# A change to a kernel

A Trainium2 kernel in raw Bass. Each change is traced through the code before it is run; then its result is given, and at the end why.

## The inputs

From the reference program:

~~~python
D_MODEL = 1024
BATCH = 1
SEQ = 512
DEPTH = 2
HEAD_DIM = 64
FOX_HEADS = 8
NSA_HEADS = 8
NSA_KV_HEADS = 2
NSA_GROUP = NSA_HEADS // NSA_KV_HEADS
CMP_BLOCK = 32
CMP_STRIDE = 16
CMP_HIDDEN = 4 * HEAD_DIM
SEL_BLOCK = 64
SEL_TOPK = 16
WINDOW = 512
Q_BLOCK = 128
ROPE_THETA = 500000.0
ROPE_DIM = HEAD_DIM // 4
D_FF = 4 * D_MODEL
RMS_EPS = 1e-6
FORGET_BIAS_INIT = 3.0
FORCE_SCORE = 1e6
NEG_BIG = -1e30
FOX_W = FOX_HEADS * HEAD_DIM
NSA_W = NSA_HEADS * HEAD_DIM
KV_W = NSA_KV_HEADS * HEAD_DIM
SPLITS = (FOX_W, FOX_W, FOX_W, FOX_HEADS, NSA_W, 6 * KV_W, 3 * NSA_HEADS, D_MODEL, D_MODEL)
D_IN = sum(SPLITS)
GRID_W = 64
ROPE_THETA_2 = 10000.0
EPS = 1e-6
PLE_DIM = 256
MLA_HEADS = 8
MLA_Q_LORA = 256
MLA_KV_LORA = 128
MLA_NOPE = 64
MLA_ROPE = 32
MLA_V = 64
GLA_HEADS = 4
GLA_DK = 64
GLA_DV = 128
GLA_GATE_RANK = 16
GLA_GATE_NORM = 16.0
GLA_CHUNK = 64
GQA_HEADS = 16
GQA_KV_HEADS = 4
GQA_HEAD_DIM = 64
N_EXPERTS = 16
EC_CAPACITY_FACTOR = 2
EXPERT_FF = 1024
def setup_inputs(seed=0):
    out = dict(first_inputs(seed))
    for name, value in second_inputs(seed + 1).items():
        if name != "x":
            out[name + "_2"] = value
    return out
def setup_inputs(seed=0):
    import zlib
    import numpy as np
    out = dict(_drawn_inputs(seed))
    spreads = {}
    factors = {'norm_mix': 5.205,
     'b_forget': 3.276,
     'cmp_pos': 8.0,
     'cmp_b1': 8.0,
     'cmp_b2': 6.051,
     'norm_mlp': 3.282,
     'mla_q_norm_2': 8.0,
     'mla_kv_norm_2': 8.0,
     'gla_gate_b_fwd_2': 8.0,
     'gla_gate_w_bwd_2': 3.178,
     'gla_gate_b_bwd_2': 8.0,
     'gla_norm_2': 8.0,
     'gqa_q_norm_2': 8.0,
     'gqa_k_norm_2': 8.0,
     'ple_gate_b_2': 8.0}
    for name, (base, spread) in spreads.items():
        noise = np.random.default_rng([zlib.crc32(name.encode()), seed]).standard_normal(out[name].shape)
        drawn = base * np.exp(spread * noise) if base else spread * noise
        out[name] = __import__('jax').numpy.asarray(drawn.astype(out[name].dtype))
    for name, factor in factors.items():
        out[name] = (out[name] * factor).astype(out[name].dtype)
    return out
~~~

## The kernel

This version passes the check below. Parts that the changes do not touch are left out, as marked.

~~~python
from contextlib import ExitStack, contextmanager
import itertools
import numpy as np
import concourse.bass as bass
from concourse import mybir
F32 = mybir.dt.float32
F32R = mybir.dt.float32r
U32 = mybir.dt.uint32
ALU = mybir.AluOpType
ACT = mybir.ActivationFunctionType
AX = mybir.AxisListType
P = 128
T = 512
TT = T // P
# ... lines 15 to 18 left out
RING = 4
# ... lines 20 to 71 left out
    bank = SEMS.banks[SEMS.now]
# ... lines 73 to 94 left out
class Ring:
    def __init__(self, nc, ctx):
        self.slots = ctx.enter_context(sbuf(nc, "w_ring", [P, RING, SLOT], F32))
        self.sets = [[ctx.enter_context(nc.semaphore(f"w_ready{a}{s}")) for s in range(RING)] for a in range(2)]
# ... lines 99 to 101 left out
    def prefetch(self, eng, tiles, n=RING):
        for s, t in enumerate(tiles[:n]):
            for dst, src in t.load(self.slot(s, t.kc, t.n)):
                eng.dma_start(dst, src).then_inc(self.sets[self.now][s], 16)
# ... lines 106 to 122 left out
def gemm(nc, label, ps, ring, tiles, pre=0, nxt=(), lead=None, also=(), side=None, banks=NB, kept=None):
    rms = lead.rms if lead else None
    n_w = sum(t.kc > 0 for t in tiles)
    ready = ring.sets[ring.now] if n_w else ()
    ring.now ^= n_w > 0
    with ExitStack() as ctx:
# ... lines 129 to 134 left out
        def home(n):
            return whole.index(n) % SPLITS
        def last_in_home(n):
            return whole[whole.index(n) - SPLITS] if whole.index(n) >= SPLITS else None
# ... lines 139 to 144 left out
        landed, per_slot = [], [0] * RING
        for n, t in enumerate(tiles[:n_w]):
            per_slot[n % RING] += 16 * len(t.load(ring.slot(n, t.kc, t.n)))
            landed.append(per_slot[n % RING])
# ... lines 149 to 159 left out
        bank = [k % banks if o.bank is None else o.bank for k, o in enumerate(outs)]
        before = [max((j for j in range(k) if bank[j] == bank[k] and (outs[j].a or outs[j].v)), default=None) for k in range(len(outs))]
        names = "out_done hi_done split evac_a evac_v chain_a chain_v also flipped lead_hi lead_done"
        with stage(nc, label, f"{names} {side.names}" if side else names, clear=ready) as (block, s):
            s.update(done_a=done_a, done_v=done_v)
            @block.sync
            def _(sp):
# ... lines 167 to 185 left out
                for j, t in enumerate(nxt[:RING]):
# ... lines 187 to 189 left out
                    for dst, src in t.load(ring.slot(j, t.kc, t.n)):
                        sp.dma_start(dst, src).then_inc(ring.sets[ring.now][j], 16)
# ... lines 192 to 194 left out
            def _(pe):
# ... lines 196 to 201 left out
                for n, t in enumerate(tiles):
# ... lines 203 to 207 left out
                    for o in outs_of[n]:
# ... lines 209 to 228 left out
                        for j, (lhsT, rhs) in enumerate(o.mm):
                            if k == 0 and n_w and j % 3 == 0 and j // 3 in cuts[:-1]:
                                pe.wait_ge(s.split, cuts.index(j // 3) + 1)
# ... lines 232 to 237 left out
            def _(act):
                chain = Chain(act, s.chain_a)
                def split(n):
                    if n >= n_w:
                        return
                    act.wait_ge(ready[n % RING], landed[n])
# ... lines 244 to 294 left out
                        dve.tensor_tensor(marks.lo[:, m:m + 1], ring.slots[:, n % RING, 0:1], marks.hi[:, m:m + 1].bitcast(F32), ALU.subtract).then_inc(s.split, 1)
                        return
                    used = tiles[n].kc * tiles[n].n
                    at = homes[home(n)]
                    dve.tensor_tensor(at.lo[:, 0:used], ring.slots[:, n % RING, 0:used], at.hi[:, 0:used].bitcast(F32), ALU.subtract).then_inc(s.split, 1)
                def flipped_lo(j0, j1):
                    for j in range(j0, j1):
                        dve.wait_ge(s.lead_hi, j + 1)
                        dve.scalar_tensor_tensor(lead.dst.lo[:, j, :], ps[:, j, :], rms.gain[:, j:j + 1] if rms else 1.0,
                                                 lead.dst.hi[:, j, :].bitcast(F32), ALU.mult, ALU.subtract).then_inc(s.lead_done, 1)
                split(0)
                if lead:
                    flipped_lo(first if n_w and parts > 1 else 0, lead.n)
                if side and LEAD in side.dve:
                    side.dve[LEAD](dve, s)
                for n in range(len(tiles)):
                    for m in ahead_of(n):
                        split(m)
                    for k in range(last[n] - len(outs_of[n]), last[n]):
                        o = outs[k]
                        if side and k in side.dve:
                            side.dve[k](dve, s)
                        if o.v:
                            if o.a:
                                dve.wait_ge(s.evac_a, done_a[k])
                            else:
                                dve.wait_ge(s.out_done, k + 1)
                            o.v(dve, ps[0:o.rows, bank[k], 0:o.cols], Names(chain=chain, s=s, k=k, done_a=done_a, done_v=done_v)).then_inc(s.evac_v, 1)
                if side and len(outs) in side.dve:
                    side.dve[len(outs)](dve, s)
            if side:
                @block.gpsimd
                def _(pool):
                    side.pool(pool, s)
def fm(w, acts, c0, rows, ks, **evac):
    return out(rows, T, [m for j, k in enumerate(ks) for m in products(w[:, j, c0:c0 + rows], acts[:, k, :])], **evac)
def tm(w, acts, i, c0, cols, ks, **evac):
    return out(P, cols, [m for j, k in enumerate(ks) for m in products(acts[:, k, i * P:(i + 1) * P], w[:, j, c0:c0 + cols])], **evac)
def to(dst, eng, scale=1.0, func=ACT.Copy):
    if eng == "A":
        return dict(a=lambda e, p, st: e.activation(dst, p, func, scale=scale))
    return dict(v=lambda e, p, st: e.tensor_scalar(dst, p, scale, None, ALU.mult))
def split_into(nc, label, jobs):
    with stage(nc, label, "hi_done done") as (block, s):
        @block.scalar
        def _(act):
            for src, dst, scale in jobs:
                act.activation(dst.hi, src, ACT.Copy, scale=1.0 if scale is None else scale).then_inc(s.hi_done, 1)
        @block.vector
        def _(dve):
            for n, (src, dst, scale) in enumerate(jobs):
                dve.wait_ge(s.hi_done, n + 1)
                if scale is None:
                    ins = dve.tensor_tensor(dst.lo, src, dst.hi.bitcast(F32), ALU.subtract)
                else:
                    ins = dve.scalar_tensor_tensor(dst.lo, src, scale, dst.hi.bitcast(F32), ALU.mult, ALU.subtract)
                ins.then_inc(s.done, 1)
def flip_into(nc, label, ps, C, jobs):
    with stage(nc, label, "flipped evac_a evac_v") as (block, s):
        @block.tensor
        def _(pe):
            for n, (src, _) in enumerate(jobs):
                if n >= NB:
                    pe.wait_ge(s.evac_v if n % 2 else s.evac_a, (n - NB) // 2 + 1)
                for i in range(TT):
                    mm = pe.transpose(ps[:, n % NB, i * P:(i + 1) * P], src(i), C.ident[:, :])
                mm.then_inc(s.flipped, 1)
        @block.scalar
        def _(act):
            for n, (_, dst) in enumerate(jobs):
                if n % 2 == 0:
                    act.wait_ge(s.flipped, n + 1)
                    act.activation(dst, ps[:, n % NB, :], ACT.Copy).then_inc(s.evac_a, 1)
        @block.vector
        def _(dve):
            for n, (_, dst) in enumerate(jobs):
                if n % 2:
                    dve.wait_ge(s.flipped, n + 1)
                    dve.tensor_copy(dst, ps[:, n % NB, :]).then_inc(s.evac_v, 1)
S_BANK, T_BANK, O_BANK = 0, 4, 6
# ... lines 375 to 381 stand in the diff
    def first_q(kb):
        return kb * P if kind == "causal" else 0
    by_act = [i in (1, 2) for _, i in units]
    def on_act(u):
        return sum(by_act[:u + 1])
    def parts_of(u):
# ... lines 388 to 393 stand in the diff
    def bank_of(g):
        return O_BANK + (chunks_done[g] - closes(g)) % 2
    pieces = [1 if c and (g == 0 or closes(g - 1)) else 0 for g, c in enumerate(gr.cmp for gr in groups)]
    mixed_by = [sum(TT + p for p in pieces[:g + 1]) for g in range(len(groups))]
# ... lines 398 to 404 stand in the diff
            probs = sb("probs", [P, LAG + 1, 2, T])
        probsT = sb("probsT", [P, sets, 2, TT, T])
        top, total, inv = (sb(n, [P, 8, 2]) for n in ("top", "total", "inv"))
        if cmp:
            pc, pcT, c_small = scratch[:, 0:2, :].rearrange("p a (i r n) -> p a i r n", i=TT, r=4), scratch[:, 2:4, :], sb("csmall", [P, 2, 32])
        names = "scored peaked maxed exped inverse normed flipped copied_a copied_v mixed o_hi o_done"
        if cmp:
            names += " sel_made c_scored c_max c_less c_exped c_sum c_inverse c_normed c_flipped c_copied"
        with stage(nc, label, names) as (block, s):
            def landing(g, i):
                n = keys(i)
                src = ps[:, T_BANK:T_BANK + 2, :].rearrange("p b n -> p (b n)")[:, 0:2 * n]
                return probsT[:, g % sets, :, 0:n // P, i * P:(i + 1) * P], src.rearrange("p (a k q) -> p a k q", a=2, q=P)
            def landed(eng, u, parts=None):
                if on_act(u):
                    eng.wait_ge(s.copied_a, on_act(u))
                if on_dve(u):
                    eng.wait_ge(s.copied_v, on_dve(u) - (parts_of(u) - parts if parts else 0))
            @block.sync
            def _(sp):
                ring.prefetch(sp, nxt, 2 if cmp else RING)
            @block.tensor
            def _(pe):
                def scores(u):
                    g, i = units[u]
                    n = keys(i)
                    if u >= 2:
                        pe.wait_ge(s.exped, 2 * (u - 1))
                    banks = [ps[:, S_BANK + 2 * (u % 2) + a, :] for a in range(2)]
                    more = []
                    for a in range(2):
                        if groups[g].bias:
                            more.append((a, *groups[g].bias(a, n), 0, n))
                    for a in range(2):
                        q, k = groups[g].qk(a)
                        mm = pe.matmul(banks[a][:, 0:n], q[:, i * P:(i + 1) * P], k[:, 0:n], start=True, stop=not more)
                    if cmp and u == 0:
                        pe.wait_ge(s.sel_made, 1)
                    for j, (a, lhsT, rhs, lo, hi) in enumerate(more):
                        mm = pe.matmul(banks[a][:, lo:hi], lhsT, rhs, start=False, stop=(j >= len(more) - 2))
                    mm.then_inc(s.scored, 1)
                def flip(u):
                    g, i = units[u]
                    n = keys(i)
                    pe.wait_ge(s.normed, u + 1)
                    if u >= 1:
                        landed(pe, u - 1)
                    flat = ps[:, T_BANK:T_BANK + 2, :].rearrange("p b n -> p (b n)")
                    for a in range(2):
# ... lines 454 to 463 stand in the diff
                            pe.wait_ge(s.o_done, chunks_done[g] - closes(g) - 1)
                        if pieces[g]:
                            r = groups[g].cmp
                            for a in range(2):
# ... lines 468 to 478 stand in the diff
                        pe.matmul(ps[:, 6 + a, :], C.ident_r[:, :], C.cmp_neg[:, :, :].unsqueeze(2).broadcast_to([P, TT, 4, 32]), start=True, stop=False)
                def cmp_scores():
                    for i in range(TT):
                        for pr in range(4):
                            for a in range(2):
                                q, k = cmp.qk(pr, a)
                                c0 = 128 * i + 32 * pr
                                mm = pe.matmul(ps[:, 6 + a, c0:c0 + 32], q[:, i * P:(i + 1) * P], k, start=False, stop=(i == TT - 1 and pr == 3))
                    mm.then_inc(s.c_scored, 1)
                def cmp_flip():
                    pe.wait_ge(s.c_normed, 1)
                    for a in range(2):
                        for i in range(TT):
                            mm = pe.transpose(ps[:, 6 + a, i * P:(i + 1) * P], pc[:, a, i, :, :].rearrange("p r n -> p (r n)"), C.ident[:, :])
                        mm.then_inc(s.c_flipped, 1)
                if cmp:
                    cmp_masks()
                for step in range(nu + LAG + 1 + TT):
                    if cmp and step == C_SCORES:
                        cmp_scores()
                    if step < nu:
# ... lines 500 to 508 stand in the diff
            def _(act):
                def exponentials(u):
                    g, i = units[u]
                    n = keys(i)
                    act.wait_ge(s.maxed, u + 1)
                    if u > LAG:
                        act.wait_ge(s.flipped, u - LAG)
                    if u >= 8:
                        act.wait_ge(s.inverse, u - 7)
                    for a in range(2):
                        act.activation(probs[:, u % (LAG + 1), a, 0:n], ps[:, S_BANK + 2 * (u % 2) + a, 0:n], ACT.Exp,
                                       bias=top[:, u % 8, a:a + 1], accum_out=total[:, u % 8, a:a + 1],
                                       scale=groups[g].sharp(i)[:, a:a + 1] if groups[g].sharp else 1.0 if mask is None else -1.0).then_inc(s.exped, 1)
                def take(u):
                    g, i = units[u]
                    if not by_act[u]:
# ... lines 525 to 531 stand in the diff
                        act.wait_ge(s.mixed, mixed_by[g])
                        act.activation(oT.hi[:, groups[g].chunk, :], ps[:, bank_of(g), :], ACT.Copy).then_inc(s.o_hi, 1)
                for step in range(nu + LAG + 2 + TT):
# ... lines 535 to 543 stand in the diff
                        act.wait_ge(s.c_flipped, 1)
                        act.activation(pcT[:, 0, :], ps[:, 6, :], ACT.Copy).then_inc(s.c_copied, 1)
                    if 0 <= step - LAG < nu:
                        take(step - LAG)
            @block.gpsimd
            def _(pool):
                for u in range(nu):
                    if cmp and u == C_SCORES + 2:
                        pool.wait_ge(s.c_inverse, 1)
                        shape = [P, 32, 32]
                        v = pc[:, :, :, :, :].rearrange("p a i r n -> p (a i r) n")
                        pool.tensor_tensor(v, v, c_small[:, 1, :].unsqueeze(2).broadcast_to(shape), ALU.mult).then_inc(s.c_normed, 1)
                    g, i = units[u]
                    n = keys(i)
                    pool.wait_ge(s.inverse, u + 1)
                    for a in range(2):
                        p = probs[:, u % (LAG + 1), a, 0:n]
                        gate = groups[g].gate(a, i) if groups[g].gate else C.ones[:, 0:1]
                        ins = pool.tensor_scalar(p, p, inv[:, u % 8, a:a + 1], gate, ALU.mult, ALU.mult)
                    ins.then_inc(s.normed, 1)
            @block.vector
            def _(dve):
                def peaks(u):
                    g, i = units[u]
                    dve.wait_ge(s.scored, u + 1)
                    b = S_BANK + 2 * (u % 2)
                    if mask is not None:
                        n = keys(i)
                        for a in range(2):
                            peak = dve.tensor_tensor_reduce(ps[:, b + a, 0:n], ps[:, b + a, 0:n], mask[:, T - n:T], -1.0, -3.0 * NEG,
                                                            ALU.add, ALU.min, top[:, u % 8, a:a + 1])
                        peak.then_inc(s.maxed, 1)
                        return
                    peak = dve.tensor_reduce(top[:, u % 8, :], ps[:, b:b + 2, 0:keys(i)], AX.X, ALU.max, negate=True)
                    if groups[g].sharp:
                        peak.then_inc(s.peaked, 1)
                        dve.wait_ge(s.peaked, u + 1)
                        peak = dve.tensor_tensor(top[:, u % 8, :], top[:, u % 8, :], groups[g].sharp(i), ALU.mult)
                    peak.then_inc(s.maxed, 1)
                def inverses(u):
                    g, i = units[u]
                    dve.wait_ge(s.exped, 2 * (u + 1))
                    if u >= 8:
                        dve.wait_ge(s.normed, u - 7)
                    dve.reciprocal(inv[:, u % 8, :], total[:, u % 8, :]).then_inc(s.inverse, 1)
                def take(u):
                    g, i = units[u]
                    if by_act[u]:
# ... lines 592 to 601 stand in the diff
                        c = groups[g].chunk
                        dve.wait_ge(s.o_hi, chunks_done[g])
                        dve.tensor_tensor(oT.lo[:, c, :], ps[:, bank_of(g), :], oT.hi[:, c, :].bitcast(F32), ALU.subtract).then_inc(s.o_done, 1)
                v = pc[:, :, :, :, :].rearrange("p a i r n -> p (a i r) n") if cmp else None
# ... lines 606 to 614 stand in the diff
                        inverses(step - 1)
                    if cmp and step == C_SCORES:
                        dve.wait_ge(s.c_scored, 1)
                        c_ps = ps[:, 6:8, :].rearrange("p a (j n) -> p (a j) n", n=32)
                        dve.tensor_reduce(c_small[:, 0, :], c_ps, AX.X, ALU.max).then_inc(s.c_max, 1)
                        dve.wait_ge(s.c_max, 1)
                        dve.tensor_tensor(v, c_ps, c_small[:, 0, :].unsqueeze(2).broadcast_to([P, 32, 32]), ALU.subtract).then_inc(s.c_less, 1)
                    if cmp and step == C_SCORES + 2:
                        dve.wait_ge(s.c_exped, 1)
                        dve.tensor_reduce(c_small[:, 0, :], v, AX.X, ALU.add).then_inc(s.c_sum, 1)
                        dve.wait_ge(s.c_sum, 1)
                        dve.reciprocal(c_small[:, 1, :], c_small[:, 0, :]).then_inc(s.c_sum, 1)
                        dve.wait_ge(s.c_sum, 2)
                        r = c_small[:, 1, :].rearrange("p (a i r) -> p a i r", a=2, i=TT)
                        for a in range(2):
                            ins = dve.tensor_tensor(r[:, a], r[:, a], cmp.gate[:, a], ALU.mult)
                        ins.then_inc(s.c_inverse, 1)
                    if cmp and step == C_FLIP:
                        dve.wait_ge(s.c_flipped, 2)
                        dve.tensor_copy(pcT[:, 1, :], ps[:, 7, :]).then_inc(s.c_copied, 1)
                    if 0 <= step - LAG < nu:
                        take(step - LAG)
def log_sigmoid(act, dve_ready, act_chain, z, t):
    act_chain.link(act.activation(t, z, ACT.Abs))
    act_chain.link(act.activation(t, t, ACT.Exp, scale=-1.0))
    act.activation(t, t, ACT.Ln, bias=1.0).then_inc(dve_ready, 1)
def first_tiles(w_in):
    return [tile(DC, 256, lambda slot, n=n: [(slot, W(w_in, DC, COL_QB + 256 * n, 256))], None) for n in range(2)]
def block1_layer(nc, ps, ring, C, x, I, l, pre, nxt):
    with ExitStack() as ctx:
        def sb(name, shape, c=ctx):
            return c.enter_context(sbuf(nc, name, shape, F32))
        w_in = I["w_in"][l]
        sga, sgb = sb("gate_a", [P, DC, T]), sb("gate_b", [P, DC, T])
        h = pair(nc, ctx, "h", [P, DC, T])
        y_tiles, mixed_of, oT_of = mix_tiles(I, l, sga, sgb)
        with ExitStack() as c2:
            kvc, qa = sb("kvc", [P, 4, T], c2), sb("qa", [P, 4, T], c2)
            kc2, vc2 = kvc[:, 0:2, :], kvc[:, 2:4, :]
            negc = c2.enter_context(sbuf(nc, "negc", [P, T], F32R))
            ka, va = (sb(n, [P, 4, T], c2) for n in ("ka", "va"))
            fg, qb = sb("fg", [32, T], c2), sb("qb", [P, 4, T], c2)
            ksd, kwd = (sb(n, [P, 2, T], c2) for n in ("ksd", "kwd"))
            vsw, g = sb("vsw", [P, TT, 256], c2), sb("g", [P, TT, 32], c2)
            later = sb("later", [P, T], c2)
            s8 = HD ** -0.5
            def columns(c0, dst, scale=1.0, j0=0):
                return tile(DC, 256, lambda slot: [(slot, W(w_in, DC, c0, 256))],
                            lambda w: [fm(w, h, 128 * j, P, range(DC), **to(dst[:, j0 + j, :], "AV"[j], scale)) for j in range(2)])
            def by_token(cols, outs):
                return tile(DC, 256, lambda slot: [(slot[:, :, a:a + w], W(w_in, DC, b, w)) for a, b, w in cols],
                            lambda w: [tm(w, h, i, 0, 256, range(DC), **to(outs[:, i, :], "AV"[i % 2])) for i in range(TT)])
            def heads(cols, evacs):
                return tile(DC, 256, lambda slot: [(slot[:, :, 128 * n:128 * n + 128], W(w_in, DC, c, 128)) for n, c in enumerate(cols)],
                            lambda w: [fm(w, h, 128 * n, P, range(DC), **evacs[n]) for n in range(2)])
            def both(dst, ahead):
                def part(e, copy, p):
                    n = 0 if e == "A" else 1
                    copy(dst[0:64, n, :], p[64 * n:64 * n + 64])
                    return copy(dst[64:128, n, 0:T - ahead], p[64 * n:64 * n + 64, ahead:T])
                return dict(a=lambda e, p, st: part("A", lambda o, i: e.activation(o, i, ACT.Copy), p),
                            v=lambda e, p, st: part("V", lambda o, i: e.tensor_copy(o, i), p))
            def gates(dst, c0, j0):
                return tile(DC, 256, lambda slot: [(slot, W(w_in, DC, c0, 256))],
                            lambda w: [fm(w, h, 128 * j, P, range(DC), **to(dst[:, j0 + j, :], "A", 1.0, ACT.Sigmoid)) for j in range(2)])
            narrow = tile(DC, 32, lambda slot: [(slot[:, :, 0:H1], W(w_in, DC, COL_F, H1)), (slot[:, :, H1:32], W(w_in, DC, COL_G, 24))],
                          lambda w: [fm(w, h, 0, 32, range(DC), **to(fg[:, :], "A"))])
            small, small_loads = compress_tables(nc, c2, I, l, (sga[0:1, 6, CMP_HID:2 * CMP_HID], sga[0:1, 7, P:P + CMP_HID]))
            tail = sb("n1_tables", [P, BANK], c2)
            side = prepare_beside(ps, C, I, fg, g, kvc, negc, (qb, ksd, kwd), sga, sgb, tail, small, small_loads)
            tiles = [columns(COL_QB + 256 * n, qb, s8, 2 * n) for n in range(2)]
            tiles += [heads([COL_KS, COL_KW], [both(ksd, 0), both(kwd, 0)])]
            tiles += [narrow, heads([COL_KC, COL_VC], [both(kc2, 1), both(vc2, 1)])]
            tiles += [columns(COL_QA + 256 * n, qa, s8, 2 * n) for n in range(2)]
            tiles += [columns(COL_KA + 256 * n, ka, 1.0, 2 * n) for n in range(2)]
            squeeze = [compressed(I["cmp_w1"][l], n, ps, C, side) for n in range(4)]
            values = [by_token([(0, COL_VA + 256 * n, 256)], va[:, :, 256 * n:256 * n + 256]) for n in range(2)]
            values.append(by_token([(0, COL_VS, 128), (128, COL_VW, 128)], vsw))
            tiles += [squeeze[0], values[0], squeeze[1], values[1], squeeze[2], values[2], squeeze[3]]
            tiles += [gates(dst, COL_GA + 1024 * m + 256 * n, 2 * n) for m, dst in enumerate((sga, sgb)) for n in range(4)]
# ... lines 695 to 699 left out
            with ExitStack() as c3:
# ... lines 701 to 703 left out
                groups = []
                for c in range(4):
                    groups.append(Names(chunk=c, qk=lambda a, c=c: (qa[rows(a), c, :], ka[rows(a), c, :]),
                                        v=lambda a, kb, c=c: va[:, kb, 128 * c + 64 * a:128 * c + 64 * a + 64],
                                        bias=lambda a, n, c=c: (sel[rows(a), 2 * c + a, :], negc[rows(a), 0:n]), gate=None, cmp=None, sharp=None))
                for c in range(4):
                    for b, kk in ((1, ksd), (2, kwd)):
                        groups.append(Names(chunk=4 + c, qk=lambda a, c=c, kk=kk: (qb[rows(a), c, :], kk[rows(a), c // 2, :]),
                                            v=lambda a, kb, c=c, b=b: vsw[:, kb, (b - 1) * 128 + c // 2 * 64:(b - 1) * 128 + c // 2 * 64 + 64],
# ... lines 713 to 716 left out
                attention(nc, "at", ps, C, groups, "causal", h, ring, y_tiles, cmp, kvc, later)
        with ExitStack() as c2:
            mixed = pair(nc, c2, "mixed", [P, DC, T])
            mixed_of.append(mixed)
            oT_of.append(h)
            w_out = residual_tiles(I["w_out"][l], mixed, DC, added(x), needs=lambda q: 8 * q + 7)
# ... lines 723 to 733 left out
def feed_forward(nc, ctx, ps, ring, C, x, w_up, w_down, gain, nxt):
# ... lines 735 to 737 left out
    a11, a_2, mix = pair(nc, ctx, "a11", [P, 4, 256]), pair(nc, ctx, "a_2", [P, 4, T]), pair(nc, ctx, "a_mix", [P, 4, 4, 256])
# ... lines 739 to 744 left out
    ready = ring.sets[ring.now]
# ... lines 746 to 769 left out
    def activations(n, k, i):
# ... lines 771 to 775 left out
        return mix[:, {Y1: S1, X2: S2, Y2: S4, X3: S3}[n], k, at]
    with stage(nc, "mlp", names, clear=ready) as (block, s):
        @block.sync
        def _(sp):
            for m in range(QUARTERS):
                if m:
                    last = m - 1
                    for n, (t, slot) in enumerate(zip(up_of(w_up, m), slots(m))):
# ... lines 784 to 786 left out
                        elif n == 1:
# ... lines 788 to 790 left out
                        elif n == 2:
# ... lines 792 to 802 left out
            for slot, t in enumerate(nxt):
                if slot == 1:
                    sp.wait_ge(s.split, splits(QUARTERS - 1, X4))
                for dst, src in t.load(ring.slot(slot, t.kc, t.n)):
                    sp.dma_start(dst, src).then_inc(ring.sets[ring.now][slot], 16)
# ... lines 808 to 864 left out
        def _(act):
            def hi(m, n):
# ... lines 867 to 869 left out
                elif n in (X1, Z, Y2):
                    act.wait_ge(ready[slot], 16 * (2 * m + 2))
                elif n == Y1:
                    act.wait_ge(s.t1, m + 1)
                elif n == X2:
                    act.wait_ge(s.t2, m + 1)
                elif n == X3:
# ... lines 877 to 891 left out
            def mixed_hi(m, which, k0, n):
                place = {S1: 1, S3: 2, S2: 3, S4: 4}[which]
                act.wait_ge(s.combined, 8 * m + (4 if k0 + n == 4 else 0) + place)
                act.activation(mix.hi[:, which, k0:k0 + n, :], mixed_of(u, which, k0, n), ACT.Copy).then_inc(s.a_hi, 1)
# ... lines 896 to 971 left out
        def _(dve):
# ... lines 973 to 985 left out
            def mixed_lo(m, which, k0, n, place):
                dve.wait_ge(s.a_hi, 14 * m + place)
                dve.tensor_tensor(mix.lo[:, which, k0:k0 + n, :], mixed_of(u, which, k0, n), mix.hi[:, which, k0:k0 + n, :].bitcast(F32), ALU.subtract).then_inc(s.a_lo, 1)
# ... lines 989 to 1138 left out
def mix_tiles(I, l, sga, sgb):
# ... lines 1140 to 1142 left out
    def second(j):
        def v(e, p, st):
            mixed = mixed_of[0]
# ... lines 1146 to 1148 left out
            st.chain.link(e.tensor_copy(mixed.hi[:, j, :], sga[:, j, :]))
            return e.tensor_tensor(mixed.lo[:, j, :], sga[:, j, :], mixed.hi[:, j, :].bitcast(F32), ALU.subtract)
# ... lines 1151 to 1156 left out
def residual_tiles(w, actT, chunks, add, row0=0, needs=None, pairwise=False):
    held, quarters = [], chunks // 4
    def piece(w, c, i, q, **more):
        return out(P, 512, [m for j in range(4) for m in products(actT[:, 4 * q + j, i * P:(i + 1) * P], w[:, j, :])],
                   bank=4 * c + i, first=(q == 0), needs=needs(q) if needs and c == 0 and i == 0 else None, **more)
    def pieces(w, c, q):
# ... lines 1163 to 1170 left out
    return [tile(4, 512, lambda slot, c=c, q=q: [(slot, W(w, 4, 512 * c, 512, row0 + 512 * q))],
                 lambda w, c=c, q=q: pieces(w, c, q)) for c in range(2) for q in range(quarters)]
# ... lines 1173 to 1254 left out
    def row(i, both=True):
# ... lines 1256 to 1454 left out
    side.update(kcmp=kcmp, vcmp=vcmp, h_tm=h_tm, blk=blk, b1=b1)
    return side
def sums_norm(nc, label, ps, C, jobs, add, back, ring=None, nxt=()):
# ... lines 1458 to 1499 left out
def even_beside(nc, ctx, ps, C, I, x, ring, n_split, cq, ckv, cs, gq, gk, lr, og, small, gains, add, back):
# ... lines 1501 to 1514 left out
    landed = 16 * len(tables)
# ... lines 1516 to 1535 left out
    def square_queries(act, s):
        act.wait_ge(s.e_tables, landed)
# ... lines 1538 to 1548 left out
    def sums_and_gates(pe, s):
        pe.wait_ge(s.e_tables, landed)
# ... lines 1551 to 1642 left out
    def mix(*ns):
        def go(dve, s):
            for n in ns:
                c, d = jobs[n]
                dve.wait_ge(s.e_exped, 3 * n + 3)
                if n == 0:
                    dve.wait_ge(s.evac_a, s.done_a[6])
                    dve.wait_ge(s.evac_v, s.done_v[7])
                dve.tensor_tensor(spare[:, n, :], gk[:, c, :], spare[:, n, :], ALU.mult)
                dve.tensor_tensor(qg[d][:, c, :], gq[:, c, :], ex[n % 2][:, 0, :], ALU.mult)
                dve.tensor_tensor(kg[d][:, c, :], gk[:, c, :], ex[n % 2][:, 1, :], ALU.mult).then_inc(s.e_mixed, 1)
        return go
# ... lines 1655 to 1683 left out
    side = beside(names, sp,
# ... lines 1685 to 1687 left out
                  {2: final_norm(0), 3: final_norm(1), 4: final_norm(2), 5: final_norm(3), 7: inverses, 9: scale, 10: logs, 11: scans,
                   13: totals, 14: then(rest_of_chunks, left_over), 16: mix(0), 17: mix(1), 19: mix(2), 20: mix(3),
                   22: keep_v(1), 24: keep_v(3)},
                  pool, {3: load_tables})
    side.update(qg=qg, kg=kg, kut=cum[:, :, :].rearrange("p (c d) t -> p c d t", c=2), dec=dec)
    return side
def gla(nc, ps, ring, C, I, G, v, r, og, nxt):
    nch = T // GC
    with ExitStack() as ctx:
# ... lines 1697 to 1704 left out
        groups = [(i, d) for i in range(TT) for d in range(2)]
        order = [[(n, n + 1) for n in range(nch - 1)], [(n, n - 1) for n in range(nch - 1, 0, -1)]]
        updates = [(step, d) for step in range(nch - 1) for d in range(2)]
        behind = (1, 2, 4, 6, 7, 9, 11, 12)
        with stage(nc, "gs", "small_in zeroed grown updated scored masked mixed out_done squares reduced std inverse scaled silu") as (block, s):
# ... lines 1710 to 1722 left out
            def _(pe):
                def scores(g):
                    i, d = groups[g]
# ... lines 1726 to 1732 left out
                def mix(g):
                    i, d = groups[g]
                    pe.wait_ge(s.masked, g + 1)
                    for h in range(4):
                        mm = pe.matmul(ps[:, O_BANK_G + i, h * P:(h + 1) * P], att[:, d, h % 2, h // 2 * P:(h // 2 + 1) * P],
                                       v[:, i, h * P:(h + 1) * P], start=(h == 0 and d == 0), stop=False, skip_group_check=True)
                    mm.then_inc(s.mixed, 1)
                def states(i):
                    parts = [(n, c, d) for n in (2 * i, 2 * i + 1) for c in range(2) for d in range(2) if (d, n) not in ((0, 0), (1, nch - 1))]
                    for n, c, d in parts:
                        b = (n % 2) * GC
                        mm = pe.matmul(ps[b:b + GC, O_BANK_G + i, c * 256:(c + 1) * 256], qg[d][:, c, n * GC:(n + 1) * GC],
                                       st[:, d, c, n, :], start=False, stop=((n, c, d) == parts[-1]), skip_group_check=True)
                    mm.then_inc(s.out_done, 1)
                for m, (step, d) in enumerate(updates):
                    n, _ = order[d][step]
# ... lines 1749 to 1755 left out
                    if m in behind:
                        scores(behind.index(m))
                        if behind.index(m):
                            mix(behind.index(m) - 1)
                mix(len(groups) - 1)
# ... lines 1761 to 1772 left out
            def _(dve):
                def keep(g):
                    i, d = groups[g]
                    if g == 0:
                        dve.wait_ge(s.zeroed, 1)
                        dve.wait_ge(s.small_in, 16 * 9)
                    dve.wait_ge(s.scored, g + 1)
                    if g >= 2:
                        dve.wait_ge(s.mixed, g - 1)
                    dve.copy_predicated(att[:, d, :, :], mask[:, d, :, :].bitcast(U32),
                                        ps[:, S_BANK_G:S_BANK_G + 2, 0:256]).then_inc(s.masked, 1)
                for m, (step, d) in enumerate(updates):
                    n, to = order[d][step]
# ... lines 1786 to 1794 left out
                    if m in behind:
                        keep(behind.index(m))
# ... lines 1797 to 1813 left out
def mla_tiles(w_uq, w_ukv, cs, late):
# ... lines 1815 to 1828 left out
    def by_part(w, kc, order):
        def load(slot):
            moves = []
            for k in range(kc):
                src, c = w[k * P:(k + 1) * P, :].rearrange("p (h e) -> p h e", h=8), 0
                for a, b in order:
# ... lines 1835 to 1886 left out
def even_mixer(nc, outer, ps, ring, C, I, x, mixT, og, nxt):
    w_in, w_uq, w_ukv = I["w_in_even_2"][0], I["w_uq_2"][0], I["w_ukv_2"][0]
    E = EVEN
    with ExitStack() as ctx:
# ... lines 1891 to 1930 left out
        groups = [Names(chunk=c, qk=lambda a, c=c: (qh[:, 2 * c + a, :], kh[:, 2 * c + a, :]),
                        v=lambda a, kb, c=c: vm[:, kb, HD * (2 * c + a):HD * (2 * c + a) + HD], bias=None, gate=None, cmp=None, sharp=None) for c in range(4)]
        attention(nc, "mla", ps, C, groups, "full", mixT, ring, nxt)
# ... lines 1934 to 1936 left out
def odd_mixer(nc, ps, ring, C, I, x, mixT, nxt):
    w_in = I["w_in_odd_2"][0]
    with ExitStack() as ctx:
# ... lines 1940 to 1964 left out
        groups = [Names(chunk=c, qk=lambda a, c=c: (q[rows(a), c, :], k[rows(a), c // 2, :]),
                        v=lambda a, kb, c=c: v[:, kb, HD * (c // 2):HD * (c // 2) + HD], bias=None, gate=None, cmp=None,
                        sharp=lambda i, c=c: rq[:, i, 2 * c:2 * c + 2]) for c in range(8)]
        attention(nc, "gqa", ps, C, groups, "full", mixT, ring, nxt)
HEAD_BANKS = 4
def heads_beside(nc, ctx, ps, C, I, q, k, rq):
# ... lines 1971 to 1974 left out
    before = [sum(x.shape[1] for x, _ in turning[:n]) for n in range(len(turning) + 1)]
# ... lines 1976 to 1987 left out
    def query(c):
        def a(e, p, st):
            if c >= 4:
                e.wait_ge(st.s.n_summed, 1 + (c - 4) // 2 + 1)
            elif c == 0:
# ... lines 1993 to 2120 left out
    side.update(query=query)
    return side
ROUTE_A, ROUTE_B = 6, 7
def route_beside(nc, ctx, ps, C, x, xT, pt, pT, pb, I, iota, pos, aff_s, E, i):
# ... lines 2125 to 2133 left out
    def sp(sp, s):
# ... lines 2135 to 2139 left out
        for m in range(AHEAD):
            dst = E.front[:, m, :].rearrange("p (k n) -> p k n", k=2)
            sp.dma_start(dst, expert_rows(E.order, RING + m)).then_inc(E.ready[m], 16)
# ... lines 2143 to 2270 left out
def expert_rows(order, n):
    w, q, a = order[n // 8], n // 2 % 4, n % 2
# ... lines 2273 to 2275 left out
def expert_tiles(order):
    return [tile(2, D, lambda slot, n=n: [(slot, expert_rows(order, n))], None) for n in range(RING)]
# ... lines 2278 to 2288 left out
def experts(nc, ps, ring, C, w1, w3, w2, acc, x, iota, pos, aff_s, E, i, gain, bias, pT, w_p, store=None, nxt=()):
    order = (w1, w3, w2)
    quarters = D // 256
    pairs, turns, W2_PAIR = quarters * len(order), NE // 2, 2 * quarters
# ... lines 2293 to 2297 left out
    with ExitStack() as ctx:
# ... lines 2299 to 2309 left out
        ready = ring.sets[ring.now] + E.ready
# ... lines 2311 to 2329 left out
        with stage(nc, f"ex{i}", names, clear=ready) as (block, s):
# ... lines 2331 to 2333 left out
            def _(sp):
                def fetch(it, m):
                    w, q, a = order[m // (2 * quarters)], m // 2 % quarters, m % 2
# ... lines 2337 to 2348 left out
                for j, t in enumerate(nxt[:RING]):
                    sp.wait_ge(s.tiles_done, tiles_done(turns - 1, per - slots + j))
                    for dst, src in t.load(ring.slot(j, t.kc, t.n)):
                        sp.dma_start(dst, src).then_inc(ring.sets[ring.now][j], 16)
# ... lines 2353 to 2372 left out
            def _(pe):
# ... lines 2374 to 2389 left out
                def embed(n):
# ... lines 2391 to 2394 left out
                    elif n == 1:
# ... lines 2396 to 2407 left out
                def turn(it):
                    for m in range(pairs):
# ... lines 2410 to 2434 left out
                        for kk, half in by_half if m == pairs - 1 else sorted(by_half):
                            k = 2 * q + kk
                            for a in range(2):
# ... lines 2438 to 2443 left out
                                elif m == pairs - 1 and kk == 1:
# ... lines 2445 to 2588 left out
def ple_tiles(I, i, xT, pb, C, acc, w_p):
# ... lines 2590 to 2592 left out
        bank = (4 * n + t) % ROUTE_A
# ... lines 2594 to 2596 left out
        return out(P, 512, mm, bank=bank, first=False, **to(acc[0][:, t, cols], "A", 1.0, ACT.Sigmoid))
    def keep(w):
        w_p.append(w)
        return []
    return ([tile(4, 512, lambda slot, n=n, q=q: [(slot, W(I["ple_gate_w_2"][i], 4, 512 * n, 512, 512 * q))],
                  lambda w, n=n, q=q: [gate(w, n, q, t) for t in range(TT)]) for n in range(2) for q in range(2)]
            + [tile(2, D, lambda slot: [(slot, W(I["ple_w_2"][i], 2, 0, D))], keep)])
def block2_layer(nc, ps, ring, C, x, I, i, store, nxt):
# ... lines 2605 to 2618 left out
    with ExitStack() as ctx:
# ... lines 2620 to 2626 left out
        E = Names(front=front, xe=xe, sel_now=sel_now, pos_now=pos_now, aff_now=aff_now,
                  ready=[ctx.enter_context(nc.semaphore(f"ex{i}_ready{n}")) for n in range(AHEAD)], order=[I[n][i] for n in ("w1_2", "w3_2", "w2_2")])
        w_kept, pT = pair(nc, ctx, f"plw{i}", [P, SLOT]), pair(nc, ctx, f"pT{i}", [P, 2, T])
        with ExitStack() as c2:
# ... lines 2631 to 2635 left out
            gemm(nc, f"pl{i}", ps, ring, ple, RING, expert_tiles(E.order),
                 flips(C, lambda i, j: x[:, i, j * P:(j + 1) * P], xT, halves=True), side=side, banks=ROUTE_A, kept=w_kept)
        experts(nc, ps, ring, C, I["w1_2"][i], I["w3_2"][i], I["w2_2"][i], acc, x, iota, pos, aff_s, E, i, I["ln2_g_2"][i], I["ln2_b_2"][i], pT, w_p[0], store, nxt)
def build(nc, I, result, sizes=None):
# ... lines 2640 to 2642 left out
        SEMS.update(banks=[[ctx.enter_context(nc.semaphore(f"stage{a}_{n}")) for n in range(MOST_NAMES)] for a in range(2)], now=0, used=[])
        ps = ctx.enter_context(nc.psum_tensor("ps", [P, NB, BANK], F32))
# ... lines 2645 to 2710 left out
def kernel(**inputs):
# ... lines 2712 to 2718 left out
    aps = {n: nc.dram_tensor(f"in_{n}", a.shape, mybir.dt.from_np(a.dtype), kind="ExternalInput").ap() for n, a in arrays.items()}
    result = nc.dram_tensor("result", (1, T, D), F32, kind="ExternalOutput").ap()
# ... lines 2721 to 2723 left out
~~~

## The check

Each version is built for the chip and then run in the instruction-level simulator with its race detector on. The run must end, and the outputs must be finite and agree with the reference within bounds. A version can fail by a data race, a semaphore race, a deadlock, NaN or inf, wrong values, a read of memory that it has not written, or a refusal by the build. The simulator fills memory that was never written with NaN and refuses most reads of bytes that still belong to an earlier tile.

## Change 1, to the kernel above

~~~diff
--- before.py
+++ after.py
@@ -375,7 +375,8 @@
 LAG = 3
 C_SCORES, C_FLIP = 2, LAG + TT - 1
 def attention(nc, label, ps, C, groups, kind, oT, ring, nxt, cmp=None, scratch=None, mask=None):
-    units = [(g, i) for g in range(len(groups)) for i in range(TT)]
+    order = range(TT - 1, -1, -1) if kind == "causal" else range(TT)
+    units = [(g, i) for g in range(len(groups)) for i in order]
     nu = len(units)
     def keys(i):
         return {"causal": (i + 1) * P, "full": T}[kind]
@@ -388,6 +389,9 @@
         return 2 if kind == "causal" and units[u][1] == TT - 1 else 1
     def on_dve(u):
         return sum(parts_of(v) for v in range(u + 1) if not by_act[v])
+    def mix_step(u):
+        return u + (LAG + 2 if kind == "causal" and u >= TT else LAG + TT)
+    keep_at = {mix_step(TT * g + TT - 1) + 1: g for g in range(len(groups))}
     def closes(g):
         return g == len(groups) - 1 or groups[g + 1].chunk != groups[g].chunk
     chunks_done = [sum(closes(j) for j in range(g + 1)) for g in range(len(groups))]
@@ -398,7 +402,7 @@
     with ExitStack() as ctx:
         def sb(name, shape):
             return ctx.enter_context(sbuf(nc, f"{label}_{name}", shape, F32))
-        sets = 1 if kind == "causal" else 2
+        sets = 2
         if cmp:
             probs = ring.slots[:, 2:4, :].rearrange("p a (b c n) -> p (a b) c n", b=2, c=2)
         else:
@@ -454,10 +458,15 @@
                         for kb in range(n // P):
                             mm = pe.transpose(flat[:, a * n + kb * P:a * n + (kb + 1) * P], probs[:, u % (LAG + 1), a, kb * P:(kb + 1) * P], C.ident[:, :])
                     mm.then_inc(s.flipped, 1)
-                def mix(g, kb):
-                    opens = g == 0 or closes(g - 1)
-                    if kb == 0:
-                        landed(pe, TT * g + TT - 1, 1)
+                def mix(u):
+                    g = u // TT
+                    kb = units[u][1] if kind == "causal" else u % TT
+                    opens, starts = g == 0 or closes(g - 1), u % TT == 0
+                    if kind == "causal":
+                        landed(pe, u, 1)
+                    elif starts:
+                        landed(pe, TT * g + TT - 1)
+                    if starts:
                         if cmp and g == 0:
                             pe.wait_ge(s.c_copied, 2)
                         if opens and chunks_done[g] - closes(g) > 1:
@@ -468,11 +477,9 @@
                                 mm = pe.matmul(ps[64 * a:64 * a + 64, bank_of(g), :], cmp.v[r, :], pcT[r, a, :], start=True, stop=False)
                             mm.then_inc(s.mixed, 1)
                     q0 = first_q(kb)
-                    if parts_of(TT * g + TT - 1) > 1 and kb == TT // 2:
-                        landed(pe, TT * g + TT - 1)
                     for a in range(2):
                         mm = pe.matmul(ps[64 * a:64 * a + 64, bank_of(g), q0:T], groups[g].v(a, kb), probsT[:, g % sets, a, kb, q0:T],
-                                       start=(opens and kb == 0 and not pieces[g]), stop=(closes(g) and kb == TT - 1))
+                                       start=(opens and starts and not pieces[g]), stop=(closes(g) and u % TT == TT - 1), skip_group_check=True)
                     mm.then_inc(s.mixed, 1)
                 def cmp_masks():
                     for a in range(2):
@@ -500,9 +507,9 @@
                         scores(step)
                     if cmp and step == C_FLIP:
                         cmp_flip()
-                    u = step - LAG - 1 - (TT - 1)
-                    if 0 <= u < nu:
-                        mix(u // TT, u % TT)
+                    for u in range(nu):
+                        if mix_step(u) == step:
+                            mix(u)
                     if 0 <= step - LAG < nu:
                         flip(step - LAG)
             @block.scalar
@@ -525,7 +532,7 @@
                         return
                     act.wait_ge(s.flipped, u + 1)
                     if g >= sets:
-                        act.wait_ge(s.mixed, mixed_by[g - 1] - (TT - 1 - i) if kind == "causal" else mixed_by[g - 2])
+                        act.wait_ge(s.mixed, mixed_by[g - 2])
                     act.activation(*landing(g, i), ACT.Copy).then_inc(s.copied_a, 1)
                 def keep(g):
                     if closes(g):
@@ -535,9 +542,8 @@
                     if cmp and step == C_SCORES + 1:
                         act.wait_ge(s.c_less, 1)
                         act.activation(pc[:, :, :, :, :], pc[:, :, :, :, :], ACT.Exp).then_inc(s.c_exped, 1)
-                    u = step - LAG - 2 - (TT - 1)
-                    if u >= 0 and u % TT == TT - 1:
-                        keep(u // TT)
+                    if step in keep_at:
+                        keep(keep_at[step])
                     if step < nu:
                         exponentials(step)
                     if cmp and step == C_FLIP:
@@ -592,10 +598,10 @@
                         return
                     dve.wait_ge(s.flipped, u + 1)
                     if g >= sets:
-                        dve.wait_ge(s.mixed, mixed_by[g - 1] - (TT - 1 - i) if kind == "causal" else mixed_by[g - 2])
+                        dve.wait_ge(s.mixed, mixed_by[g - 2])
                     dst, src = landing(g, i)
                     step = keys(i) // P // parts_of(u)
-                    for k in range(0, keys(i) // P, step):
+                    for k in range(keys(i) // P - step, -1, -step):
                         dve.tensor_copy(dst[:, :, k:k + step, :], src[:, :, k:k + step, :]).then_inc(s.copied_v, 1)
                 def keep(g):
                     if closes(g):
@@ -606,9 +612,8 @@
                 for step in range(nu + LAG + 2 + TT):
                     if cmp and step == 0:
                         dve.tensor_copy(cmp.sel[:, :, :], C.heads.unsqueeze(2).broadcast_to([P, H1, P])).then_inc(s.sel_made, 1)
-                    u = step - LAG - 2 - (TT - 1)
-                    if u >= 0 and u % TT == TT - 1:
-                        keep(u // TT)
+                    if step in keep_at:
+                        keep(keep_at[step])
                     if step < nu:
                         peaks(step)
                     if 1 <= step <= nu:
~~~

### Trace

1. Hunks in order.
   - `order` reverses the causal units, so each group runs i = 3, 2, 1, 0.
   - `mix_step` and `keep_at` give new step numbers for PE mixes and for `keep` on ACT and DVE.
   - `sets = 2` gives causal `probsT` a second set.
   - `mix(u)` takes kb from the unit, waits per unit, opens on the first unit and passes `skip_group_check=True`.
   - The PE loop runs `mix(u)` where `mix_step(u) == step`.
   - ACT and DVE `take` wait for `mixed_by[g - 2]`. The DVE parts are copied from high key blocks down.
   - `keep` is called from `keep_at`.

2. Unit order and `landing`. For u=0, i=3 and n=512, so `probsT[:, 0, :, 0:4, 384:512]` is written. `mix(0)` has kb=3 and q0=384, and reads only that query block. u=1 (i=2) writes queries 256:384, and `mix(1)` with kb=2 reads 256:512. u=3 (i=0) writes 0:128 for key block 0, and `mix(3)` reads 0:512. Every key block read belongs to a query block already flipped, so no unwritten bytes are read.

3. Split copy at i=3. `parts_of` is 2 and step is 2, so `range(2, -1, -2)` gives k=2 and then k=0. `landed(pe, u, 1)` waits for `on_dve(u) - 1`, which is the part with blocks 2 and 3. kb=3 needs block 3. For u=1, `on_dve(1)` is 2, both parts. This is covered by `eng.wait_ge(s.copied_v, on_dve(u) - ...)`.

4. Accumulation. A fox group opens with columns 384:512 and start set. The Trainium skill's PSUM page says the first matmul clears the written-bits of the whole 2 KiB bank over the quadrants written. kb=2 therefore overwrites 256:384 and adds on 384:512, and so on down. The halves at partitions 0 and 64 use separate quadrants. The values are right if the mixes of a bank run in sequence. What the group check does with the unskipped opener of `pieces` cannot be read from the printed lines.

5. Does reuse of a `probsT` set hold? Group 2 writes set 0 after `mixed_by[0]` = 4. The count's meaning depends on PE order, so the steps are run by hand with LAG=3, TT=4. u=0..3 give 7, 8, 9, 10. u=4..7 give 9, 10, 11, 12. PE order is then: step 7 mix 0; step 8 mix 1; step 9 mix 2, mix 4; step 10 mix 3, mix 5; step 11 mix 6; step 12 mix 7.

6. `mixed` therefore reads 1, 2, 3 after mixes 0, 1, 2, then 4 after mix 4 and 5 only after mix 3. `pieces[0]` and `pieces[1]` are 0, and `mixed_by[0]` is 4. `keep_at[11]` is group 0. ACT runs `act.wait_ge(s.mixed, mixed_by[g])` with 4, which mix 4 satisfies before mix 3 has run.

7. Does another ACT wait cover mix 3? Before step 11 ACT has run `exponentials(10)`, which needs `maxed` 11 and so `scores(10)`. PE issues that before mix 3 in step 10. It also needs `flipped` 7, from `flip(6)` in step 9, and `inverse` 3. `take(7)` returns on ACT, since i=0 is not by ACT. None of these orders mix 3. ACT then reads `ps[:, bank_of(0), :]`, bank 6, while PE may write bank 6. That is an unordered PSUM access in any version that gets built.

8. For the set reuse, `take(8)` on DVE waits for `flipped` 9. `flip(8)` is issued in step 11, after mix 3, and TensorE matmuls complete in program order. That reuse is covered.

9. Space for `probsT`. The old shape [P,1,2,4,512] F32 is 16384 bytes per partition, and the new one is 32768. During the block 1 attention the printed tensors are as follows.
   - x, indexed [P,4,1024]: 16384. Ring, 4 slots of 2048 words: 32768 (`tile(DC,256)`, and `probs` needs n=512). Sum 49152.
   - `gate_a`, `gate_b`: 32768, sum 81920. h pair, hi and lo: 32768, sum 114688.
   - `kvc` 8192, `qa` 8192, `negc` 2048, `ka` and `va` 16384: sum 149504.
   - `fg` 2048 (reserved on all partitions), `qb` 8192, `ksd` and `kwd` 8192, `vsw` 4096, `g` 512: sum 172544.
   - `later` 2048, `n1_tables` 2048: sum 176640.
   - New `probsT` 32768, `top`/`total`/`inv` 192, `csmall` 256: sum 209856.
   - `C.ident`, `C.ident_r`, `C.cmp_neg`, 512 each: sum 211392.

10. The Trainium skill's SBUF page gives 224 KiB less a 16 KiB descriptor scratch, about 208 KiB or 212992 bytes. Against about 208 KiB, about 1,400 bytes remain. Still to place are `cmp.sel`, filled with shape `[P, H1, P]`, which is 8*128*4 = 4096 bytes; `C.heads` and the small tables. With `sel` as its own tensor the sum is 215488, which is above about 208 KiB before the rest.

11. Could `sel` be a view of dead memory? Its allocation stands in the left-out lines 701 to 703. `kvc` holds `pc` and `pcT`, `later` is passed in as well, and `fg` and `n1_tables` are 2048 each. A separate `c3` scope opened after the gemm suggests a new allocation. The same total with one set is about 199104 plus small tensors, which fits. It also explains why `probs` borrows ring slots 2:4 and why only 2 slots are prefetched. A further 16384 bytes exceeds that room.

12. The other kinds had `sets` 2 already and keep u+7, so their sums and order of mixes do not change.

13. Ranking. The allocation is met first, at build: 215488 bytes plus small tensors against about 208 KiB, with the hidden placement of `sel` as the uncertainty. If the build accepts it, the `keep(0)` read of bank 6 against mix 3 is a data race. A pass would require both findings to be wrong. The forecast is a refusal for lack of SBUF space, with the race as the second candidate.

Verdict before the run: the build refuses it (chance of passing: 4 in 100).

### Result

The version failed with a data race.

~~~text
PsumBankConflict: PSUM bank conflict (core 0): Activation READ(ps) and the earlier PE WRITE(ps) both use PSUM bank 6, partitions 0-31, and nothing orders them: the earlier instruction is PE instruction #1292 and engine Activation is only synchronized with PE instructions through #1291.
Prior Instruction I-2085 :  PE Matmult wait:S[stage0_8]>=3 out=[dt.float32@ps_set+3072:[[4096, 64], [1, 512]]] in=[dt.float32@at_probsT_37_set:[[8192, 128], [1, 512]], dt.float32@va_18_set:[[2048, 128], [1, 64]]] start_tensor_calc=False stop_tensor_calc=True tile_size=(128, 64) tile_position=(0, 0) 
Current Instruction I-2777 : ACT Activation wait:S[stage0_9]>=4 out=[dt.float32r@h_hi_12_set:[[4096, 128], [1, 512]]] in=[dt.float32@ps_set+3072:[[4096, 128], [1, 512]], 0, 1, 0] func=ActivationFunctionType.Copy  update:S[stage0_10]++1
~~~

## Why change 1 failed

Another version passed the same check. Against the failing version:

~~~diff
--- before.py
+++ after.py
@@ -389,15 +389,16 @@
         return 2 if kind == "causal" and units[u][1] == TT - 1 else 1
     def on_dve(u):
         return sum(parts_of(v) for v in range(u + 1) if not by_act[v])
-    def mix_step(u):
-        return u + (LAG + 2 if kind == "causal" and u >= TT else LAG + TT)
-    keep_at = {mix_step(TT * g + TT - 1) + 1: g for g in range(len(groups))}
     def closes(g):
         return g == len(groups) - 1 or groups[g + 1].chunk != groups[g].chunk
     chunks_done = [sum(closes(j) for j in range(g + 1)) for g in range(len(groups))]
     def bank_of(g):
         return O_BANK + (chunks_done[g] - closes(g)) % 2
     pieces = [1 if c and (g == 0 or closes(g - 1)) else 0 for g, c in enumerate(gr.cmp for gr in groups)]
+    early = TT * pieces.index(1) if kind == "causal" else nu
+    def mix_step(u):
+        return u + LAG + (TT if u < early else 3 if u < early + 2 else 2)
+    keep_at = {mix_step(TT * g + TT - 1) + 1: g for g in range(len(groups))}
     mixed_by = [sum(TT + p for p in pieces[:g + 1]) for g in range(len(groups))]
     with ExitStack() as ctx:
         def sb(name, shape):
@@ -460,9 +461,9 @@
                     mm.then_inc(s.flipped, 1)
                 def mix(u):
                     g = u // TT
-                    kb = units[u][1] if kind == "causal" else u % TT
+                    kb = u % TT if u < early else units[u][1]
                     opens, starts = g == 0 or closes(g - 1), u % TT == 0
-                    if kind == "causal":
+                    if u >= early:
                         landed(pe, u, 1)
                     elif starts:
                         landed(pe, TT * g + TT - 1)
@@ -479,7 +480,7 @@
                     q0 = first_q(kb)
                     for a in range(2):
                         mm = pe.matmul(ps[64 * a:64 * a + 64, bank_of(g), q0:T], groups[g].v(a, kb), probsT[:, g % sets, a, kb, q0:T],
-                                       start=(opens and starts and not pieces[g]), stop=(closes(g) and u % TT == TT - 1), skip_group_check=True)
+                                       start=(opens and starts and not pieces[g]), stop=(closes(g) and u % TT == TT - 1))
                     mm.then_inc(s.mixed, 1)
                 def cmp_masks():
                     for a in range(2):
~~~

The deciding rule comes from the code. `mixed` counts mixes in the order PE issues them, so `act.wait_ge(s.mixed, mixed_by[g])` covers group g only if all its mixes come before any later group's.

In the failing version `mix_step` gives u=3 step 10 and u=4 step 9. PE issues mixes 0, 1, 2, 4, 3. `mixed_by[0]` is 4, so mix 4, which writes bank 7, satisfies the wait before mix 3. At step 11, `keep(0)` on ACT reads bank 6.

The message agrees: I-2777 waits for 4, and I-2085 (PE #1292) waits for `copied_v` 3, which is `landed(pe, 3, 1)`. It writes all 512 columns of bank 6 with stop set. ACT is synchronized through #1291, likely the last matmul of `scores(10)`, reached through `maxed`.

The repair cures it with `early` = 16. Mixes 0 to 15 run at u+7, 16 and 17 at u+6, and the rest at u+5. No step number falls below its predecessor's, so the fourth increment is mix 3.

On a chip nothing orders the pair either. The Trainium skill's PSUM page says an actual overlap on one bank and quadrant raises `PSUM_COLLISION` and mostly spoils the read. Whether timing would keep them apart was not run, since mix 3 directly follows `scores(10)`, while ACT first awaits the peaks.

The trace in hindsight. Steps 5 to 7 found the exact race, with the right order, count and missing wait. Step 13 ranked it below a space refusal that steps 10 and 11 had not established. Step 10 added 4096 bytes for `cmp.sel`, "With `sel` as its own tensor the sum is 215488", and step 11 upheld this although it had just said that the allocation stands in left-out lines.

The printed subtotal, 211392 bytes, was below about 208 KiB. The overflow therefore rested on an unprinted allocation, while the race rested on printed lines. The message shows that the build accepted the doubled tensor: `at_probsT_37_set` has a row step of 8192 elements, 32768 bytes. The passing version keeps `sets = 2`, so the space refusal, ranked first, does not exist there. Where `sel` lies is not printed.

Step 11's reading of the borrowed ring slots as a sign of too little room for 16384 more bytes was an inference that the build refuted.

To carry over. When a change gives units of work different step offsets, list the issue order across the boundary and check that every counted semaphore value still names the same instructions. Rank a fault traced in printed lines above a space total that passes the limit only through an unprinted allocation.
